# A change to a kernel

A Trainium2 kernel in Tile. Each change is traced through the code before it is run; then its result is given, and at the end why.

## The inputs

From the reference program:

~~~python
D_MODEL = 2048
BATCH = 1
SEQ = 512
DEPTH = 1
FOX_HEAD_DIM = 128
FOX_WIDTH = D_MODEL // 2
FOX_HEADS = FOX_WIDTH // FOX_HEAD_DIM
RWKV_HEAD_DIM = 64
RWKV_WIDTH = D_MODEL // 2
RWKV_HEADS = RWKV_WIDTH // RWKV_HEAD_DIM
DECAY_LORA = max(32, int(round(D_MODEL ** 0.5 * 1.8 / 32)) * 32)
AAA_LORA = max(32, int(round(D_MODEL ** 0.5 * 1.8 / 32)) * 32)
Q_BLOCK = 128
RMS_EPS = 1e-6
GN_EPS = 64e-5
L2_EPS = 1e-12
FOX_SIZES = (FOX_WIDTH, FOX_WIDTH, FOX_WIDTH, FOX_WIDTH, FOX_HEADS)
RWKV_SIZES = (RWKV_WIDTH, RWKV_WIDTH, RWKV_WIDTH, RWKV_WIDTH, DECAY_LORA, AAA_LORA)
FOX_COLS = sum(FOX_SIZES)
RWKV_COLS = sum(RWKV_SIZES)
IN_COLS = FOX_COLS + RWKV_COLS + 2 * D_MODEL
kernel_name = "fox_rwkv7_gated_parallel_hybrid"
_drawn_inputs = setup_inputs
def setup_inputs(seed: int = 0) -> dict:
    key = jax.random.key(seed)
    ks = jax.random.split(key, 20)
    n = jax.random.normal
    L, D = DEPTH, D_MODEL
    return {
        "x": n(ks[0], (BATCH, SEQ, D), jnp.float32),
        "norm_gain": 1.0 + 0.05 * n(ks[1], (L, D), jnp.float32),
        "w_in": n(ks[2], (L, D, IN_COLS), jnp.float32) * D ** -0.5,
        "fox_forget_bias": 3.0 + 0.5 * n(ks[3], (L, FOX_HEADS), jnp.float32),
        "rwkv_shift_mix": jax.random.uniform(ks[4], (L, RWKV_COLS), jnp.float32),
        "rwkv_w0": jax.random.uniform(ks[5], (L, RWKV_WIDTH), jnp.float32, -6.5, -1.5),
        "rwkv_w2": n(ks[6], (L, DECAY_LORA, RWKV_WIDTH), jnp.float32) * 0.5 * DECAY_LORA ** -0.5,
        "rwkv_a0": 0.1 * n(ks[7], (L, RWKV_WIDTH), jnp.float32),
        "rwkv_a2": n(ks[8], (L, AAA_LORA, RWKV_WIDTH), jnp.float32) * AAA_LORA ** -0.5,
        "rwkv_k_k": 0.85 + 0.05 * n(ks[9], (L, RWKV_WIDTH), jnp.float32),
        "rwkv_k_a": 1.0 + 0.05 * n(ks[10], (L, RWKV_WIDTH), jnp.float32),
        "rwkv_r_k": -0.04 + 0.02 * n(ks[11], (L, RWKV_HEADS, RWKV_HEAD_DIM), jnp.float32),
        "rwkv_ln_w": 1.0 + 0.05 * n(ks[12], (L, RWKV_WIDTH), jnp.float32),
        "rwkv_ln_b": 0.02 * n(ks[13], (L, RWKV_WIDTH), jnp.float32),
        "w_proj_fox": n(ks[14], (L, FOX_WIDTH, D), jnp.float32) * FOX_WIDTH ** -0.5,
        "w_proj_rwkv": n(ks[15], (L, RWKV_WIDTH, D), jnp.float32) * RWKV_WIDTH ** -0.5,
        "w_out": n(ks[16], (L, D, D), jnp.float32) * D ** -0.5,
        "final_norm_gain": 1.0 + 0.05 * n(ks[17], (D,), jnp.float32),
    }
def setup_inputs(seed=0):
    import zlib
    import numpy as np
    out = dict(_drawn_inputs(seed))
    spreads = {}
    factors = {'rwkv_w2': 8.0,
     'rwkv_a0': 6.271,
     'rwkv_k_k': 4.531,
     'rwkv_k_a': 4.337,
     'rwkv_r_k': 4.888,
     'rwkv_ln_w': 4.73,
     'rwkv_ln_b': 8.0}
    for name, (base, spread) in spreads.items():
        noise = np.random.default_rng([zlib.crc32(name.encode()), seed]).standard_normal(out[name].shape)
        drawn = base * np.exp(spread * noise) if base else spread * noise
        out[name] = __import__('jax').numpy.asarray(drawn.astype(out[name].dtype))
    for name, factor in factors.items():
        out[name] = (out[name] * factor).astype(out[name].dtype)
    return out
~~~

## The kernel

This version passes the check below. Parts that the changes do not touch are left out, as marked.

~~~python
import math
from contextlib import ExitStack
import concourse.bass as bass
import concourse.tile as tile
from concourse import mybir
from concourse.masks import make_identity
from concourse._compat import with_exitstack
F32 = mybir.dt.float32
F32R = mybir.dt.float32r
AF = mybir.ActivationFunctionType
ALU = mybir.AluOpType
AX = mybir.AxisListType
PSUM = bass.MemoryType.PSUM
DRAM = bass.MemoryType.DRAM
P = 128
D = 2048
T = 512
KC = D // P
NP = 8
NH = 8
CH = 64
NC = T // CH
LORA = 96
FW = 1024
RW0 = 4 * FW + NH
GA0 = RW0 + 4 * FW + 2 * LORA
GB0 = GA0 + D
RMS_EPS = 1e-6
GN_EPS = 64e-5
L2_EPS = 1e-12
DECAY = math.exp(-0.5)
BIG = 3.0e38
R_MU, R_MUW, R_MUA, R_W0, R_A0, R_KK, R_KA, R_RK, R_LNW, R_LNB = 0, 32, 33, 34, 42, 50, 58, 66, 74, 82
RS = 4
HP = 300
HF = 100
HV = 300
BB = 2
AHEAD = 8
SQ2 = 6
SQ3 = 14
RAWS = 5
LAG = {"in": 3.57, "vt0": 11.25, "vt": 1.47, "sc0": 9.77, "sc": 8.02, "bt": 1.78, "inv": 5.04, "sub": 42.0, "gp": 2.84, "ch": 1.31, "z": 1.2, "sa": 1.6, "st": 2.01, "gn": 3.3, "gv": 1.42, "f0": 4.37, "f1": 2.11, "f2": 11.56, "f3": 3.14, "f4": 4.67, "f5": 16.0, "f6": 1.12}
@with_exitstack
def hybrid_layer(
    ctx: ExitStack,
    tc: tile.TileContext,
    x, norm_gain, w_in, fox_forget_bias, rwkv_shift_mix, rwkv_w0, rwkv_w2, rwkv_a0, rwkv_a2,
    rwkv_k_k, rwkv_k_a, rwkv_r_k, rwkv_ln_w, rwkv_ln_b, w_proj_fox, w_proj_rwkv, w_out,
    final_norm_gain, out,
):
    nc = tc.nc
    V, S, G, PE = nc.vector, nc.scalar, nc.gpsimd, nc.tensor
    x = x[0]
    out = out[0]
    w_in = w_in[0]
    const = ctx.enter_context(tc.tile_pool(name="const", bufs=1))
    dram = ctx.enter_context(tc.tile_pool(name="dram", bufs=1, space=DRAM))
    hpool = ctx.enter_context(tc.tile_pool(name="hpool", bufs=1, reuse_waits="tile"))
    wpool = ctx.enter_context(tc.tile_pool(name="wpool", bufs=1))
    psm = ctx.enter_context(tc.tile_pool(name="psm", bufs=1, space=PSUM))
    clock = [0.0]
    class Worker:
        def __init__(self, gen, after):
            self.gen, self.after, self.ready, self.done = gen, after, clock[0], False
        def runnable(self):
            return not self.done and all(w is None or w.done for w in self.after)
        def step(self):
            try:
                self.ready = clock[0] + next(self.gen)
            except StopIteration:
                self.done = True
    workers = []
    def spawn(gen, after=(), first=True):
        w = Worker(gen, after)
        workers.insert(0, w) if first else workers.append(w)
        return w
    def step_one(force=False):
        live = [w for w in workers if w.runnable()]
        ready = [w for w in live if w.ready <= clock[0]]
        if not ready and force and live:
            ready = [min(live, key=lambda w: w.ready)]
            clock[0] = max(clock[0], ready[0].ready)
        if ready:
            ready[0].step()
            workers[:] = [w for w in workers if not w.done]
        return bool(ready)
    def drive(main):
        for item in main:
            if item == "wait":
                step_one(force=True)
            while step_one():
                pass
        while workers:
            step_one(force=True)
    def until(cond):
        while not cond():
            yield "wait"
    def mm(out, lhsT, rhs, start=True, stop=True, **kw):
        n = 1
        for d in rhs.shape[1:]:
            n *= d
        if rhs.dtype == F32R:
            clock[0] += max(n, 256) / 2370
        else:
            clock[0] += max(4 * n, {128: 514, 64: 230, 32: 150}.get(lhsT.shape[-1], 514)) / 2370
        PE.matmul(out, lhsT=lhsT, rhs=rhs, start=start, stop=stop, **kw)
    def tr(out, in_):
        clock[0] += 0.107
        PE.transpose(out, in_, ident)
    def ps_mm(name):
        return psm.tile([P, T], F32, tag="mm", bufs=2, name=name)
    def ps_ms(name):
        return psm.tile([P, T], F32, tag="ms", bufs=3, name=name)
    def ps_y(name):
        return psm.tile([P, T], F32, tag="y", bufs=1, name=name)
    def ps_ch(name):
        return psm.tile([P, 2, CH], F32, tag="ch", bufs=2, name=name)
    ctx.enter_context(tc.manual_schedule(engines={mybir.EngineType.PE, mybir.EngineType.SP}))
    ident = const.tile([P, P], F32, name="ident")
    make_identity(nc, ident)
    xload = ExitStack()
    xpool = xload.enter_context(tc.tile_pool(name="xpool", bufs=1))
    start = ExitStack()
    start.enter_context(tc.manual_schedule(engines={mybir.EngineType.Activation, mybir.EngineType.DVE}))
    eps_rms = const.tile([P, 1], F32, name="eps_rms")
    V.memset(eps_rms, RMS_EPS)
    junk = xpool.tile([P, D], F32, name="junk")
    S.activation(junk[:, 0:1], eps_rms, AF.Sqrt)
    grow = xpool.tile([KC, P], F32, name="grow")
    G.dma_start(grow, norm_gain.rearrange("o (r c) -> (o r) c", c=P))
    xts = [xpool.tile([P, D], F32, tag="xt", bufs=4, name=f"x_{tb}") for tb in range(4)]
    def load_x(eng, tb, hf):
        cols = slice(hf * 1024, (hf + 1) * 1024)
        eng.dma_start(xts[tb][:, cols], x[tb * P:(tb + 1) * P, cols])
# ... lines 136 to 138 left out
    prow = xpool.tile([P, P], F32, name="prow")
    V.memset(prow, 0.0)
    flat = lambda a: a.rearrange("o (r c) -> (o r) c", c=P)
    def load_params():
        nc.sync.dma_start(prow[R_MU:R_MU + 32, :], flat(rwkv_shift_mix[:, 0:4 * FW]))
        nc.sync.dma_start(prow[R_MUW:R_MUW + 1, 0:LORA], rwkv_shift_mix[:, 4 * FW:4 * FW + LORA])
        nc.sync.dma_start(prow[R_MUW:R_MUW + 1, LORA:LORA + NH], fox_forget_bias)
        nc.sync.dma_start(prow[R_MUA:R_MUA + 1, 0:LORA], rwkv_shift_mix[:, 4 * FW + LORA:4 * FW + 2 * LORA])
        for r0, src in ((R_W0, rwkv_w0), (R_A0, rwkv_a0), (R_KK, rwkv_k_k), (R_KA, rwkv_k_a),
                        (R_LNW, rwkv_ln_w), (R_LNB, rwkv_ln_b)):
            nc.sync.dma_start(prow[r0:r0 + 8, :], flat(src))
        nc.sync.dma_start(prow[R_RK:R_RK + 8, :], rwkv_r_k.rearrange("o (r e) c -> (o r) (e c)", e=2))
    eps_gn = const.tile([P, 1], F32, name="eps_gn")
    V.memset(eps_gn, GN_EPS)
    hhi = hpool.tile([P, KC, T], F32R, tag="hi", name="hhi")
    hlo = hpool.tile([P, KC, T], F32R, tag="lo", name="hlo")
    sss = [xpool.tile([P, 4], F32, name=f"ss_{tb}") for tb in range(4)]
    def norm_rows(tb, scale=True):
        xt, ss = xts[tb], sss[tb]
        for hf in range(2):
            S.activation(junk[:, 0:1024], xt[:, hf * 1024:(hf + 1) * 1024], AF.Square, accum_out=ss[:, hf:hf + 1])
        V.tensor_tensor(ss[:, 0:1], ss[:, 0:1], ss[:, 1:2], ALU.add)
        S.activation(ss[:, 2:3], ss[:, 0:1], AF.Sqrt, bias=eps_rms, scale=1.0 / D)
        V.reciprocal(ss[:, 3:4], ss[:, 2:3])
        if scale:
            scale_rows(tb)
    def scale_rows(tb):
        xt, ss = xts[tb], sss[tb]
        for q in range(4):
            sl = slice(q * 512, (q + 1) * 512)
            V.tensor_scalar(xt[:, sl], xt[:, sl], ss[:, 3:4], None, ALU.mult)
    def turn(hf, j):
        t = slice(256 * hf, 256 * hf + 256)
        n = j // 2 % 5
        pt = (ps_ms if n < 3 else ps_mm if n < 4 else ps_y)(f"xT_{hf}_{j}")
        for i in range(2):
            for b in range(2):
# ... lines 176 to 182 left out
    HK = 4
# ... lines 184 to 186 left out
    def load_raw(name, srcs, nk, M):
        raw = wpool.tile([P, nk, M], F32, tag="raw", bufs=RAWS, name=f"raw_{name}")
        for off, src in srcs:
            nc.sync.dma_start(raw[:, :, off:off + src.shape[1]], src.rearrange("(k p) m -> p k m", p=P))
        return raw
    def next_piece():
        i = used[0]
        used[0] += 1
        while len(raws) < min(i + (RAWS + 1 if i > 3 else 4), len(pieces)):
            raws.append(load_raw(*pieces[len(raws)]))
        split_pieces(i + (3 if i > 3 else 1))
        got = parts[i]
        parts[i] = None
        return got
    def split_pieces(n):
        while len(parts) < min(n, len(pieces)):
# ... lines 203 to 205 left out
            whi = wpool.tile([P, nk, M], F32R, tag="whi", bufs=4, name=f"whi_{name}")
            wlo = wpool.tile([P, nk, M], F32R, tag="wlo", bufs=4, name=f"wlo_{name}")
# ... lines 208 to 214 left out
    def add_tile(name, srcs, M=P, nk=KC):
        spec[name] = (M, nk)
        for k0 in range(0, nk, HK):
            pieces.append((f"{name}_{k0}", [(o, s[k0 * P:(k0 + HK) * P, :]) for o, s in srcs], HK, M))
    def product(ps, name, hi, lo):
        M, nk = spec[name]
        for k0 in range(0, nk, HK):
            whi, wlo = next_piece()
            for k in range(HK):
                kk = k0 + k
                mm(ps[0:M, :], whi[:, k, :], hi(kk), start=(kk == 0), stop=False)
                yield
                mm(ps[0:M, :], whi[:, k, :], lo(kk), start=False, stop=False)
                yield
                mm(ps[0:M, :], wlo[:, k, :], hi(kk), start=False, stop=(kk == nk - 1))
                yield
    def u_tile(name):
        ps = ps_mm(f"u_{name}")
        yield from product(ps, name, lambda k: hhi[:, k, :], lambda k: hlo[:, k, :])
        return ps
# ... lines 235 to 240 left out
    def add_unit(kind, i):
        if kind == "rw":
            for nm, blk in (("k", 1), ("r", 0), ("z", 3), ("v", 2)):
                c0 = RW0 + blk * FW + i * P
                add_tile(f"{nm}{i}", [(0, w_in[:, c0:c0 + P])])
        else:
            for nm, blk in (("q", 0), ("k", 1), ("v", 2), ("z", 3)):
                c0 = blk * FW + i * P
                add_tile(f"f{nm}{i}", [(0, w_in[:, c0:c0 + P])])
    for u in units:
        add_unit(*u)
    WIN = 3
# ... lines 253 to 270 left out
    gcol = xpool.tile([P, KC], F32, name="gcol")
# ... lines 272 to 277 left out
    MW = LORA + NH
    for hf in range(2):
        t = slice(256 * hf, 256 * hf + 256)
        for j in range(0, KC + AHEAD, 2):
# ... lines 282 to 294 left out
            for kk in range(j - AHEAD, j - AHEAD + 2):
                whi, wlo = wd_w[kk // 4]
                mm(ps_wd[0:MW, t], whi[:, kk % 4, :], hhi[:, kk, t], start=(kk == 0), stop=False)
                mm(ps_wd[0:MW, t], whi[:, kk % 4, :], hlo[:, kk, t], start=False, stop=False)
                mm(ps_wd[0:MW, t], wlo[:, kk % 4, :], hhi[:, kk, t], start=False, stop=(kk == KC - 1))
            if hf == 1 and j - AHEAD in (4, 8, 12):
                split_pieces(4 + (j - AHEAD) // 4)
    start.close()
    par = const.tile([P, P], F32, name="par")
# ... lines 304 to 306 left out
    par1m = const.tile([P, 34], F32, name="par1m")
    V.tensor_scalar(par1m, par[:, 0:34], -1.0, 1.0, ALU.mult, ALU.add)
    parh = const.tile([P, 16], F32, name="parh")
    V.tensor_scalar(parh, par[:, R_W0:R_W0 + 16], 0.5, None, ALU.mult)
    parka = const.tile([P, 16], F32, name="parka")
    V.tensor_scalar(parka[:, 0:8], par[:, R_KA:R_KA + 8], 0.5, None, ALU.mult)
    V.tensor_scalar(parka[:, 8:16], par[:, R_KA:R_KA + 8], -0.5, 1.0, ALU.mult, ALU.add)
    xload.close()
    cmask = const.tile([P, P], F32, name="cmask")
    G.memset(cmask, 0.0)
    G.affine_select(out=cmask, in_=cmask, compare_op=ALU.is_ge, fill=BIG, base=0, pattern=[[-1, P]], channel_multiplier=1)
    smask = const.tile([P, P], F32, name="smask")
# ... lines 319 to 325 left out
    fox = fox_stack.enter_context(tc.tile_pool(name="fox", bufs=1, reuse_waits="tile"))
    keep = fox_stack.enter_context(tc.tile_pool(name="keep", bufs=1, reuse_waits="tile"))
    KEEP = ("t0", "a", "t2", "EK")
    rw_stack = ExitStack()
    rw = rw_stack.enter_context(tc.tile_pool(name="rw", bufs=1, reuse_waits="tile"))
    vT = rw.tile([P, CH + T + CH], F32, name="vT")
    G.memset(vT[:, 0:CH], 0.0)
    G.memset(vT[:, CH + T:], 0.0)
    E1s = [rw.tile([P, NC, CH + 1], F32, name=f"E1_{i}") for i in range(2)]
    for t in E1s:
        G.memset(t[:, :, 0:1], 1.0)
    DTs = [rw.tile([P, NC, P], F32, name=f"DT_{i}") for i in range(2)]
    for t in DTs:
        G.memset(t, 0.0)
    bones = const.tile([P, P], F32R, name="bones")
    ones2 = keep.tile([P, T], F32, tag="t0", name="ones2")[:, 0:P]
# ... lines 342 to 345 left out
    def split(hi, lo, a):
        S.copy(hi, a)
        V.tensor_tensor(lo, a, hi.bitcast(F32), ALU.subtract)
    def head_sums(ps, hi, lo):
        mm(ps, bones, hi, start=True, stop=False)
        mm(ps, bones, lo, start=False, stop=True)
    delta = rw.tile([P, 8, 32], mybir.dt.bfloat16, name="delta")
    G.memset(delta, 0.0)
# ... lines 354 to 356 left out
    reset = rw.tile([P, NC, CH], mybir.dt.bfloat16, name="reset")
    G.memset(reset, 1.0)
    G.memset(reset[:, :, 0:1], 0.0)
    def shift(dst, ps, col, M=P):
        mu, mu1 = par[0:M, col:col + 1], par1m[0:M, col:col + 1]
        S.activation(dst[:, 0:1], ps[0:M, 0:1], AF.Copy, scale=mu1)
        S.activation(dst[:, 1:T], ps[0:M, 0:T - 1], AF.Copy, scale=mu)
        V.scalar_tensor_tensor(dst[:, 1:T], ps[0:M, 1:T], mu1, dst[:, 1:T], ALU.mult, ALU.add)
    wds, ads = ([const.tile([LORA, T], F32R, name=f"{n}{i}") for i in "hl"] for n in ("wd", "ad"))
    def three(ps, a, b, start=True, stop=True):
        mm(ps, a[0], b[0], start=start, stop=False)
        mm(ps, a[0], b[1], start=False, stop=False)
        mm(ps, a[1], b[0], start=False, stop=stop)
    wd = keep.tile([LORA, T], F32, tag="t2", name="wd")
    shift(wd, ps_wd, R_MUW, LORA)
    S.activation(wd, wd, AF.Tanh)
    split(*wds, wd)
    F0, F1 = LORA, LORA + NH
    fx = keep.tile([P, T], F32, tag="t0", name="fx")
    S.activation(fx[F0:F1], ps_wd[F0:F1, :], AF.Identity, bias=par[F0:F1, R_MUW:R_MUW + 1])
    fa = keep.tile([P, T], F32, tag="a", name="fa")
# ... lines 378 to 381 left out
    fo = keep.tile([P, 2, T], F32, tag="EK", name="fo")[:, 0, :]
    G.memset(fo[F0:F1], 1.0)
    fc = rw.tile([P, T], F32, tag="t3", name="fc")
    V.tensor_tensor_scan(fc[F0:F1], fo[F0:F1], fx[F0:F1], 0.0, ALU.mult, ALU.add)
    c_dram = dram.tile([NH, T], F32, name="c_dram")
    G.dma_start(c_dram, fc[F0:F1])
    oa_d = dram.tile([NH, P, T], F32, name="oa_d")
    ob_d = dram.tile([NP, P, T], F32, name="ob_d")
    def tt(eng, o, a, b, op=ALU.mult):
        eng.tensor_tensor(o, a, b, op)
    def c3(a):
        return a.rearrange("p (c t) -> p c t", t=CH)
    hs = [slice(0, 64), slice(64, 128)]
    free = {}
    made, zs = {}, {}
    def rwkv_prep(p, r, k):
        def w(tag, shape=(P, T), n=None, bufs=1, dt=F32):
            return (keep if tag in KEEP else rw).tile(list(shape), dt, tag=tag, name=f"{n or tag}_{p}", bufs=bufs)
        def col(base):
            return par[:, base + p:base + p + 1]
        v = vT[:, CH:CH + T]
        E1, DT = E1s[p % 2], DTs[p % 2]
        lora = w("W", (LORA, 2, P), n="lora")
        nc.sync.dma_start(lora[:, 0, :], rwkv_w2[0][:, p * P:(p + 1) * P])
        nc.sync.dma_start(lora[:, 1, :], rwkv_a2[0][:, p * P:(p + 1) * P])
        lo2 = [w("lora", (LORA, 2, P), dt=F32R, n="lora_h"), w("Wt", (LORA, 2, P), dt=F32R, n="lora_l")]
        split(*lo2, lora)
        ksq = w("t2", n="ksq")
        S.activation(ksq, k, AF.Square, scale=col(R_KK))
        khi, klo = w("t3", n="khi", dt=F32R), w("t0", n="klo", dt=F32R)
        split(khi, klo, ksq)
        yield LAG["in"]
        psk = ps_ms(f"kn_{p}")
        head_sums(psk, khi, klo)
        ps = ps_ms(f"lw_{p}")
        three(ps, [l[:, 0, :] for l in lo2], wds)
        t0 = w("t0", n="tz")
        S.activation(t0, ps, AF.Tanh, bias=parh[:, p:p + 1], scale=0.5)
        V.tensor_scalar(t0, t0, -0.5 * DECAY, -0.5 * DECAY, ALU.mult, ALU.add)
        V.tensor_tensor_scan(t0, reset.rearrange("p c t -> p (c t)"), t0, 0.0, ALU.mult, ALU.add)
        S.activation(E1[:, :, 1:CH + 1], c3(t0), AF.Exp)
        EK = w("EK", (P, 2, T))
        E2, kp = EK[:, 0, :], EK[:, 1, :]
        S.activation(E2, t0, AF.Exp, scale=-1.0)
        ps = ps_ms(f"la_{p}")
        three(ps, [l[:, 1, :] for l in lo2], ads)
        a = w("a")
        S.activation(a, ps, AF.Tanh, bias=parh[:, 8 + p:9 + p], scale=0.5)
        S.activation(kp, a, AF.Identity, bias=parka[:, 8 + p:9 + p], scale=parka[:, p:p + 1])
        G.tensor_scalar(a, a, 0.5, 0.5, ALU.mult, ALU.add)
        tt(V, kp, kp, k)
        t3 = w("t3", n="kn")
        S.activation(t3, psk, AF.Sqrt)
        V.tensor_scalar(t3, t3, L2_EPS, None, ALU.max)
        for q4 in range(RS):
            sl = slice(q4 * T // RS, (q4 + 1) * T // RS)
            V.reciprocal(t3[:, sl], t3[:, sl])
        kk = t3
        V.scalar_tensor_tensor(kk, k, col(R_KK), t3, ALU.mult, ALU.mult)
        AR = w("AR", (P, NC, 2 * CH), bufs=2)
        V.scalar_tensor_tensor(AR[:, :, 0:CH], c3(kk), -1.0, E1[:, :, 0:CH], ALU.mult, ALU.mult)
        tt(V, AR[:, :, CH:], c3(r), E1[:, :, 1:CH + 1])
        BK = w("BK", (P, NC, 2 * CH))
        tt(G, kk, kk, a)
        for q in range(2):
            h = hs[q]
            tt(V, BK[h, :, 64 - 64 * q:128 - 64 * q], c3(kp)[h], c3(E2)[h])
        for q in range(2):
            h = hs[q]
            tt(V, BK[h, :, 64 * q:64 * q + 64], c3(kk)[h], c3(E2)[h])
        t2 = w("t2", n="rkk")
        V.scalar_tensor_tensor(t2, r, col(R_RK), kp, ALU.mult, ALU.mult)
        rhi, rlo = w("t0", n="rhi", dt=F32R), w("t3", n="rlo", dt=F32R)
        split(rhi, rlo, t2)
        free["rk"] = p
        yield LAG["vt0"]
        while free.get("vin", -1) < p:
            yield 1.0
        SV, AV = w("SV", (P, NC, 2, CH), bufs=2), w("AV", (P, NC, 2, CH), bufs=2)
        for w0 in (0, 4, 8):
            ps = ps_ms(f"vt_{p}_{w0}").rearrange("p (c t) -> p c t", c=4)
            n = min(4, 9 - w0)
            for i in range(n):
                tr(ps[:, i, :], vT[:, (w0 + i) * CH:(w0 + i) * CH + P])
            n0 = min(n, 8 - w0)
            if n0 > 0:
                S.copy(SV[64:128, w0:w0 + n0, 0, :], ps[64:128, 0:n0, 0:64])
            s1 = 1 if w0 == 0 else 0
            S.copy(SV[0:64, w0 + s1 - 1:w0 + n - 1, 1, :], ps[0:64, s1:n, 64:128])
            yield LAG["vt"]
        ps = ps_ms(f"bn_{p}")
        head_sums(ps, rhi, rlo)
        bonus = w("bonus", bufs=BB)
        tt(V, bonus, ps, v)
        free["v"] = p
        for q in range(2):
            h = hs[1 - q]
            vm = w(f"vm{q}", (P, NC))
            V.tensor_reduce(vm[h], SV[h, :, q, :], AX.X, ALU.add)
            V.scalar_tensor_tensor(SV[h, :, q, :], vm[h].unsqueeze(2).broadcast_to([64, NC, CH]), -1.0 / 64,
                                   SV[h, :, q, :], ALU.mult, ALU.add)
            G.tensor_copy(AV[h, :, q, :], SV[h, :, q, :])
            G.memset(SV[hs[q], 0, q, :], 0.0)
        yield LAG["sc0"]
        while free.get("chain", -1) < p - 2:
            yield 1.0
        Gm = w("G", (P, NC, 2, 2, CH), bufs=2)
        mask4 = smask.rearrange("p (k t) -> p k t", k=2)[:, None].broadcast_to([P, 4, 2, CH])
        for hf in range(2):
            cs = slice(4 * hf, 4 * hf + 4)
            pss = [ps_ms(f"sc_{p}_{hf}_{q}").rearrange("p (c t) -> p c t", c=4) for q in range(2)]
            for c in range(4):
                for q in range(2):
                    h = hs[q]
                    mm(pss[q][:, c, :], BK[h, 4 * hf + c, :], AR[h, 4 * hf + c, :])
            for q in range(2):
                tt(V, Gm[:, cs, :, q, :], pss[q].rearrange("p c (k t) -> p c k t", k=2), mask4)
            yield LAG["sc"]
        l_d = dram.tile([32, 32, 32], F32, tag="l_d", bufs=2, name=f"l_d_{p}")
        for q in range(2):
            for b in range(2):
                o = 64 * q + 32 * b
                nc.sync.dma_start(l_d[16 * q + 8 * b:16 * q + 8 * b + 8].rearrange("c s t -> s c t"),
                                  Gm[o:o + 32, :, 0, q, 32 * b:32 * b + 32])
        Lt = w("EK", (P, 32, 32), n="Lt")
        for g in range(4):
            nc.sync.dma_start(Lt[32 * g:32 * g + 32], l_d)
        V.memset(Lt.rearrange("p s t -> p (s t)")[:, 0:1024:33], 1.0)
        W = w("W", (P, 8, 32))
        V.tensor_copy(W, delta)
        tmp = w("Wt", (P, 8, 32))
        for i in range(1, 32):
            tt(V, tmp[:, :, 0:i + 1], W[:, :, 0:i + 1],
               Lt[:, 0:i + 1, i].unsqueeze(1).broadcast_to([P, 8, i + 1]))
            V.tensor_reduce(W[:, :, i], tmp[:, :, 0:i + 1], AX.X, ALU.add)
        free["rw"] = p
        yield LAG["sub"]
        w_d = dram.tile([32, 4, 256], F32, tag="w_d", bufs=2, name=f"w_d_{p}")
        for g in range(4):
            nc.sync.dma_start(w_d[:, g, :], W[32 * g:32 * g + 32].rearrange("p a b -> p (a b)"))
        w_d4 = w_d.rearrange("b g (j i) -> (g j) b i", i=32)
        W1 = w("W", (P, NC, 32), n="W1")
        for q in range(2):
            nc.sync.dma_start(W1[64 * q:64 * q + 32], w_d4[:, 16 * q:16 * q + 8, :])
        for q in range(2):
            for b in range(2):
                o = 64 * q + 32 * b
                nc.sync.dma_start(DT[o:o + 32, :, o:o + 32], w_d4[:, 16 * q + 8 * b:16 * q + 8 * b + 8, :])
        A1 = w("Wt", (P, NC, 32), n="A1")
        for q in range(2):
            h = slice(64 * q, 64 * q + 32)
            V.transpose(A1[h].rearrange("p a b -> p (a b)"), W1[h].rearrange("p a b -> p (a b)"))
        yield LAG["inv"]
        while free.get("chain", -1) < p - 1:
            yield 1.0
        BT = w("BT", (P, NC, P))
        for hf in range(2):
            ps = ps_ms(f"bt_{p}_{hf}")
            for c in range(4):
                tr(ps[:, c * P:(c + 1) * P], BK[:, 4 * hf + c, :])
            S.copy(BT[:, 4 * hf:4 * hf + 4, :], ps.rearrange("p (c t) -> p c t", c=4))
            yield LAG["bt"]
        gp = ps_ms(f"gp_{p}").rearrange("p (c t) -> p c t", t=32)
        for c in range(NC):
            for q in range(2):
                h = slice(64 * q, 64 * q + 32)
                h2 = slice(64 * q + 32, 64 * q + 64)
                mm(gp[h2, c, :], Gm[h, c, 0, q, 32:64], A1[h, c, :], tile_position=(64 * q, 64 * q + 32))
        GP = w("W", (P, NC, 32), n="GP")
        for q in range(2):
            h2 = slice(64 * q + 32, 64 * q + 64)
            (V.tensor_copy if q else S.copy)(GP[h2], gp[h2, 0:NC, :])
        yield LAG["gp"]
        dp = ps_ms(f"dp_{p}").rearrange("p (c t) -> p c t", t=32)
        for c in range(NC):
            for q in range(2):
                h = slice(64 * q, 64 * q + 32)
                h2 = slice(64 * q + 32, 64 * q + 64)
                mm(dp[h, c, :], GP[h2, c, :], DT[h2, c, h2], tile_position=(64 * q + 32, 64 * q))
        for q in range(2):
            h = slice(64 * q, 64 * q + 32)
            (V.tensor_copy if q else S.copy)(DT[h, :, 64 * q + 32:64 * q + 64], dp[h, 0:NC, :])
            S.copy(Gm[hs[q], :, 0, q, :], AR[hs[q], :, 0:CH])
        made[p] = (AR, BT, DT, SV, AV, Gm, E1, bonus)
    def rwkv_chain(p):
        def w(tag, shape=(P, T), n=None, bufs=1, dt=F32):
            return (keep if tag in KEEP else rw).tile(list(shape), dt, tag=tag, name=f"{n or tag}_{p}", bufs=bufs)
        def col(base):
            return par[:, base + p:base + p + 1]
        AR, BT, DT, SV, AV, Gm, E1, bonus = made.pop(p)
        yield LAG["ch"]
        for c in range(NC):
            with tc.high_priority(offset=HP):
                zp = ps_ch(f"z_{p}_{c}")
                mm(zp, Gm[:, c, 0].rearrange("p q t -> p (q t)"), SV[:, c])
                zt = w("zt", (P, CH), bufs=2)
                V.tensor_copy(zt[hs[0]], zp[hs[0], 0, :])
                S.copy(zt[hs[1]], zp[hs[1], 1, :])
                pre = w("pre", (P, CH))
                if c < NC - 1:
                    for q in range(2):
                        S.activation(pre[hs[q]], SV[hs[q], c, q, :], AF.Copy, scale=E1[hs[q], c, CH:CH + 1])
            yield LAG["z"]
            with tc.high_priority(offset=HP):
                sa = ps_ch(f"sa_{p}_{c}")
                mm(sa[:, 0, :], DT[:, c, :], zt)
                V.tensor_copy(AV[hs[0], c, 0, :], sa[hs[0], 0, :])
                S.copy(AV[hs[1], c, 1, :], sa[hs[1], 0, :])
            yield LAG["sa"]
            if c < NC - 1:
                with tc.high_priority(offset=HP):
                    st = ps_ch(f"st_{p}_{c}")
                    mm(st, BT[:, c, :], AV[:, c])
                    for q in range(2):
                        V.scalar_tensor_tensor(SV[hs[q], c + 1, q, :], st[hs[q], q, :], E1[hs[q], c, CH:CH + 1],
                                               pre[hs[q]], ALU.mult, ALU.add)
                yield LAG["st"]
        y = psm.tile([P, NC, CH], F32, tag="y", bufs=1, name=f"y_{p}")
        for c in range(NC):
            for q in range(2):
                mm(y[hs[q], c, :], SV[hs[q], c, q, :], AR[hs[q], c, CH:], start=(c == 0), stop=False,
                   skip_group_check=True)
        for c in range(NC):
            for q in range(2):
                mm(y[hs[q], c, :], AV[:, c, q, :], Gm[:, c, 1, q, :], start=False, stop=(c == NC - 1),
                   skip_group_check=True)
        yield LAG["st"]
        free["chain"] = p
        z = zs.pop(p)
        with tc.high_priority(offset=HV):
            yf = y.rearrange("p c t -> p (c t)")
            ysq = ps_ms(f"ysq_{p}")
            S.activation(ysq, yf, AF.Square)
            yhi, ylo = w("y", n="yhi", dt=F32R), w("y2", n="ylo", dt=F32R)
            split(yhi, ylo, ysq)
        yield LAG["gv"]
        ps = ps_ms(f"yv_{p}")
        head_sums(ps, yhi, ylo)
        t3 = w("y2", n="ysd")
        S.activation(t3, ps, AF.Sqrt, bias=eps_gn, scale=1.0 / 64)
        for q4 in range(RS):
            sl = slice(q4 * T // RS, (q4 + 1) * T // RS)
            V.reciprocal(t3[:, sl], t3[:, sl])
        t2 = w("y")
        tt(V, t2, yf, t3)
        S.activation(t2, t2, AF.Identity, bias=col(R_LNB), scale=col(R_LNW))
        tt(V, t2, t2, bonus, ALU.add)
        t3 = w("y2", n="zt")
        S.activation(t3, z, AF.Tanh, scale=0.5)
        V.scalar_tensor_tensor(z, t3, 1.0, z, ALU.add, ALU.mult)
        V.scalar_tensor_tensor(t2, t2, 0.5, z, ALU.mult, ALU.mult)
        G.dma_start(ob_d[p], t2)
    SCALE = 1.0 / math.sqrt(P)
    def fox_head(h, ins):
        def w(tag, shape=(P, T), n=None, bufs=1):
            return fox.tile(list(shape), F32, tag=tag, name=f"{n or tag}_{h}", bufs=bufs)
        q, k, v, z = ins
        cb = w("fcb")
        nc.sync.dma_start(cb, c_dram[h:h + 1, :].broadcast_to([P, T]))
        yield LAG["f0"]
        pT = [w(f"fpT{b}", (P, T - b * P)) for b in range(4)]
        st = w("fst", (P, 4, 4))
        prs = [None] * 4
        def logits(i):
            with tc.high_priority(offset=HF):
                n = (i + 1) * P
                ps = ps_ms(f"fl_{h}_{i}")
                three(ps[:, 0:n], [a[:, i * P:n] for a in q], [a[:, 0:n] for a in k])
                prs[i] = pr = w("fpr", n=f"pr{i}", bufs=2)
                V.scalar_tensor_tensor(pr[:, 0:n], ps[:, 0:n], SCALE, cb[:, 0:n], ALU.mult, ALU.subtract)
                tt(V, pr[:, i * P:n], pr[:, i * P:n], cmask, ALU.subtract)
                V.tensor_reduce(st[:, i, 0:1], pr[:, 0:n], AX.X, ALU.max)
                V.tensor_scalar(st[:, i, 1:2], st[:, i, 0:1], -1.0, None, ALU.mult)
                S.activation(pr[:, 0:n], pr[:, 0:n], AF.Exp, bias=st[:, i, 1:2], accum_out=st[:, i, 2:3])
                V.reciprocal(st[:, i, 3:4], st[:, i, 2:3])
                S.activation(pr[:, 0:n], pr[:, 0:n], AF.Copy, scale=st[:, i, 3:4])
        def probs(i):
            with tc.high_priority(offset=HF):
                n = (i + 1) * P
                ps = ps_ms(f"fpt_{h}_{i}")
                for b in range(i + 1):
                    tr(ps[:, b * P:(b + 1) * P], prs[i][:, b * P:(b + 1) * P])
                for b in range(i + 1):
                    S.copy(pT[b][:, (i - b) * P:(i - b + 1) * P], ps[:, b * P:(b + 1) * P])
        logits(0)
        logits(1)
        yield LAG["f1"]
        ps = ps_ms(f"fvt_{h}")
        for b in range(4):
            tr(ps[:, b * P:(b + 1) * P], v[:, b * P:(b + 1) * P])
        vt = v
        S.copy(vt, ps)
        yield LAG["f2"]
        probs(0)
        logits(2)
        yield LAG["f3"]
        probs(1)
        logits(3)
        yield LAG["f4"]
        probs(2)
        yield LAG["f5"]
        probs(3)
        yield LAG["f6"]
        ps = ps_ms(f"fo_{h}")
        for b in range(4):
            mm(ps[:, b * P:], vt[:, b * P:(b + 1) * P], pT[b], start=(b == 0), stop=(b == 3))
        V.scalar_tensor_tensor(z, ps, 0.5, z, ALU.mult, ALU.mult)
        G.dma_start(oa_d[h], z)
    def fox_unit(i):
        yield from until(lambda: free.get("fox", -1) >= i - 1)
        ins = [[fox.tile([P, T], F32R, tag=f"f{nm}{x}", name=f"f{nm}{x}_{i}") for x in "hl"] for nm in "qk"]
        ins += [fox.tile([P, T], F32, tag=f"f{nm}", name=f"f{nm}_{i}") for nm in "vz"]
        for nm, dst in zip("qkvz", ins):
            ps = yield from u_tile(f"f{nm}{i}")
            if nm == "z":
                S.activation(dst, ps, AF.Tanh, scale=0.5)
                V.scalar_tensor_tensor(dst, dst, 1.0, ps, ALU.add, ALU.mult)
            elif nm == "v":
                S.copy(dst, ps)
            else:
                split(*dst, ps)
        def run(i=i, ins=ins):
            yield from fox_head(i, ins)
            free["fox"] = i
        spawn(run(), first=False)
    def stage1():
        ps = yield from u_tile("ad")
        ad = keep.tile([LORA, T], F32, tag="t2", name="ad")
        shift(ad, ps, R_MUA, LORA)
        split(*ads, ad)
        prep = chain = chain2 = None
        ins = {}
        for kind, i in units:
            if kind == "rw":
                for nm, blk in (("k", 1), ("r", 0), ("z", 3), ("v", 2)):
                    ps = yield from u_tile(f"{nm}{i}")
                    if nm == "k":
                        yield from until(lambda: free.get("rk", -1) >= i - 1)
                    if nm == "v":
                        yield from until(lambda: free.get("v", -1) >= i - 1)
                        dst = vT[:, CH:CH + T]
                    else:
                        dst = rw.tile([P, T], F32, tag=nm, bufs=2 if nm == "z" else 1, name=f"{nm}_{i}")
                        ins[nm] = dst
                    shift(dst, ps, R_MU + blk * 8 + i)
                    if nm == "r":
                        prep = spawn(rwkv_prep(i, ins["r"], ins["k"]), after=[prep, chain2])
                        chain2 = chain
                        chain = spawn(rwkv_chain(i), after=[prep, chain])
                    if nm == "z":
                        zs[i] = dst
                free["vin"] = i
            else:
                yield from fox_unit(i)
        yield from until(lambda: free.get("rw", -1) == 7)
        mg_stack = ExitStack()
        parts = {}
        def branch(br, src):
            ohi, olo = [], []
            for i in range(8):
                if br == 0:
                    o = mg.tile([P, T], F32, tag="oraw", bufs=4, name=f"oraw_{br}_{i}")
                    nc.sync.dma_start(o, src[i])
                else:
                    o = raw1[i]
                hi = mg.tile([P, T], F32R, tag="osp", bufs=16, name=f"ohi_{br}_{i}")
                S.copy(hi, o)
                lo = mg.tile([P, T], F32R, tag="osp", bufs=16, name=f"olo_{br}_{i}")
                V.tensor_tensor(lo, o, hi.bitcast(F32), ALU.subtract)
                ohi.append(hi)
                olo.append(lo)
            parts[br] = (ohi, olo)
        sgs = {}
        raw1 = []
        for n in range(len(merge) + WIN):
            if n == WIN:
                yield from fox_unit(7)
            if n < len(merge):
                br, j = merge[n][0:2]
                ps = yield from u_tile(f"g{br}_{j}")
                sgs[n] = keep.tile([P, T], F32, tag=KEEP[n % 4], name=f"sg_{br}_{j}")
                S.activation(sgs[n], ps, AF.Tanh, scale=0.5)
            if n >= WIN:
                br, j = merge[n - WIN][0:2]
                if n == WIN:
                    yield from until(lambda: chain.done)
                    rw_stack.close()
                    mg = mg_stack.enter_context(tc.tile_pool(name="mg", bufs=1, reuse_waits="tile"))
                    m_all = mg.tile([P, KC, T], F32, name="m_all")
                    branch(0, ob_d)
                if n - WIN == KC // 2:
                    yield from until(lambda: free["fox"] == 7)
                    raw1 = [fox.tile([P, T], F32, tag=t, name=f"raw1_{t}")
                            for t in ("fqh", "fql", "fkh", "fkl", "fv", "fz", "fcb", "fpT0")]
# ... lines 776 to 779 left out
                ohi, olo = parts[br]
                sg = sgs.pop(n - WIN)
                ps = ps_mm(f"p{br}_{j}")
                yield from product(ps, f"p{br}_{j}", lambda k: ohi[k], lambda k: olo[k])
                if br == 0:
                    V.scalar_tensor_tensor(m_all[:, j, :], sg, 1.0, ps, ALU.add, ALU.mult)
                else:
                    V.scalar_tensor_tensor(sg, sg, 1.0, ps, ALU.add, ALU.mult)
                    tt(V, m_all[:, j, :], m_all[:, j, :], sg, ALU.add)
        mhi = hpool.tile([P, KC, T], F32R, tag="hi", name="mhi")
        mlo = hpool.tile([P, KC, T], F32R, tag="lo", name="mlo")
# ... lines 791 to 799 left out
    fin = ctx.enter_context(tc.tile_pool(name="fin", bufs=1, reuse_waits="tile"))
    gain2 = fin.tile([P, D], F32, name="gain2")
    G.dma_start(gain2, final_norm_gain.unsqueeze(0).broadcast_to([P, D]))
    xo = []
    for tb in range(4):
        t = fin.tile([P, D], F32, tag="xo", bufs=4, name=f"xo_{tb}")
        G.dma_start(t, x[tb * P:(tb + 1) * P, :])
        xo.append(t)
    fst = fin.tile([P, 4, 8], F32, name="fst2")
    def banks(n):
        if n % 2 == 0:
            return [ps_mm(f"o_{n}_0"), ps_mm(f"o_{n}_1"), ps_ms(f"o_{n}_2"), ps_ms(f"o_{n}_3")]
        return [ps_ms(f"o_{n}_0"), psm.tile([P, T], F32, tag="y", bufs=1, name=f"o_{n}_1"),
                psm.tile([P, T], F32, tag="ch", bufs=2, name=f"o_{n}_2"),
                psm.tile([P, T], F32, tag="ch", bufs=2, name=f"o_{n}_3")]
    def out_mm(ps, t, kk, whi, wlo):
        ts = slice(t * P, (t + 1) * P)
        mm(ps, mhi[:, kk, ts], whi, start=(kk == 0), stop=False)
        mm(ps, mhi[:, kk, ts], wlo, start=False, stop=False)
        mm(ps, mlo[:, kk, ts], whi, start=False, stop=(kk == KC - 1))
    def residual(ps, t, n):
        o = xo[t][:, n * 512:(n + 1) * 512]
        tt(V, o, ps, o, ALU.add)
        junk = fin.tile([P, 512], F32, tag="junk", bufs=2, name=f"fj_{n}_{t}")
        S.activation(junk, o, AF.Square, accum_out=fst[:, t, n:n + 1])
        if n < 3:
            tt(G, o, o, gain2[:, n * 512:(n + 1) * 512])
        if n == 2:
            V.tensor_reduce(fst[:, t, 4:5], fst[:, t, 0:3], AX.X, ALU.add)
            V.tensor_scalar(fst[:, t, 5:6], fst[:, t, 4:5], 1.0 / D, RMS_EPS, ALU.mult, ALU.add)
    late = []
    def load_late(k):
        raw = load_raw(f"l{k}", [(0, out_rows(k, 3))], 1, 512)
        hi = fin.tile([P, 1, 512], F32R, name=f"lhi_{k}")
        S.copy(hi, raw)
        lo = fin.tile([P, 1, 512], F32R, name=f"llo_{k}")
        V.tensor_tensor(lo, raw, hi.bitcast(F32), ALU.subtract)
        late.append((hi, lo))
    for n in range(4):
        pss = banks(n)
        for kk in range(KC if n < 3 else KC // 2):
# ... lines 841 to 867 left out
_INS = ['x', 'norm_gain', 'w_in', 'fox_forget_bias', 'rwkv_shift_mix', 'rwkv_w0', 'rwkv_w2', 'rwkv_a0', 'rwkv_a2',
        'rwkv_k_k', 'rwkv_k_a', 'rwkv_r_k', 'rwkv_ln_w', 'rwkv_ln_b', 'w_proj_fox', 'w_proj_rwkv', 'w_out',
        'final_norm_gain']
_OUTS = [((1, 512, 2048), 'float32')]
def kernel(**inputs):
# ... lines 873 to 879 left out
    for name in _INS:
        a = _np.ascontiguousarray(inputs[name])
        arrays[f"in_{name}_dram"] = a
        args.append(nc.dram_tensor(f"in_{name}_dram", a.shape, _mybir.dt.from_np(a.dtype), kind="ExternalInput").ap())
    for i, (shape, dtype) in enumerate(_OUTS):
        dt = _mybir.dt.from_np(_np.dtype(dtype))
        args.append(nc.dram_tensor(f"out_{i}_dram", shape, dt, kind="ExternalOutput").ap())
# ... lines 887 to 892 left out
~~~

## The check

Each version is built for the chip and then run in the instruction-level simulator with its race detector on. The run must end, and the outputs must be finite and agree with the reference within bounds. A version can fail by a data race, a semaphore race, a deadlock, NaN or inf, wrong values, a read of memory that it has not written, or a refusal by the build. The simulator fills memory that was never written with NaN and refuses most reads of bytes that still belong to an earlier tile. Tile gives a tile its slot at its first write; tiles of one tag take their slots in the order in which the code first writes them, while other ready work may be reordered; a deadlock over slots is found when the kernel is built.

## Change 1, to the kernel above

~~~diff
--- before.py
+++ after.py
@@ -39,8 +39,8 @@
 AHEAD = 8
 SQ2 = 6
 SQ3 = 14
-RAWS = 5
-LAG = {"in": 3.57, "vt0": 11.25, "vt": 1.47, "sc0": 9.77, "sc": 8.02, "bt": 1.78, "inv": 5.04, "sub": 42.0, "gp": 2.84, "ch": 1.31, "z": 1.2, "sa": 1.6, "st": 2.01, "gn": 3.3, "gv": 1.42, "f0": 4.37, "f1": 2.11, "f2": 11.56, "f3": 3.14, "f4": 4.67, "f5": 16.0, "f6": 1.12}
+RAWS = 4
+LAG = {"in": 3.57, "vt0": 11.25, "vt": 1.47, "sc0": 5.0, "sc": 8.02, "bt": 1.78, "inv": 5.04, "sub": 42.0, "gp": 2.84, "ch": 1.31, "z": 1.2, "sa": 1.6, "st": 2.01, "gn": 3.3, "gv": 1.42, "f0": 4.37, "f1": 2.11, "f2": 11.56, "f3": 3.14, "f4": 4.67, "f5": 16.0, "f6": 1.12}
 @with_exitstack
 def hybrid_layer(
     ctx: ExitStack,
@@ -61,8 +61,8 @@
     psm = ctx.enter_context(tc.tile_pool(name="psm", bufs=1, space=PSUM))
     clock = [0.0]
     class Worker:
-        def __init__(self, gen, after):
-            self.gen, self.after, self.ready, self.done = gen, after, clock[0], False
+        def __init__(self, gen, after, rank):
+            self.gen, self.after, self.ready, self.done, self.rank = gen, after, clock[0], False, rank
         def runnable(self):
             return not self.done and all(w is None or w.done for w in self.after)
         def step(self):
@@ -71,9 +71,10 @@
             except StopIteration:
                 self.done = True
     workers = []
-    def spawn(gen, after=(), first=True):
-        w = Worker(gen, after)
-        workers.insert(0, w) if first else workers.append(w)
+    def spawn(gen, after=(), rank=9):
+        w = Worker(gen, after, rank)
+        workers.append(w)
+        workers.sort(key=lambda w: w.rank)
         return w
     def step_one(force=False):
         live = [w for w in workers if w.runnable()]
@@ -394,17 +395,19 @@
     hs = [slice(0, 64), slice(64, 128)]
     free = {}
     made, zs = {}, {}
-    def rwkv_prep(p, r, k):
+    def rwkv_front(p, r, k):
         def w(tag, shape=(P, T), n=None, bufs=1, dt=F32):
             return (keep if tag in KEEP else rw).tile(list(shape), dt, tag=tag, name=f"{n or tag}_{p}", bufs=bufs)
         def col(base):
             return par[:, base + p:base + p + 1]
         v = vT[:, CH:CH + T]
-        E1, DT = E1s[p % 2], DTs[p % 2]
-        lora = w("W", (LORA, 2, P), n="lora")
+        E1 = E1s[p % 2]
+        while free.get("bk", -1) < p - 1:
+            yield 1.0
+        lora = w("lora", (LORA, 2, P))
         nc.sync.dma_start(lora[:, 0, :], rwkv_w2[0][:, p * P:(p + 1) * P])
         nc.sync.dma_start(lora[:, 1, :], rwkv_a2[0][:, p * P:(p + 1) * P])
-        lo2 = [w("lora", (LORA, 2, P), dt=F32R, n="lora_h"), w("Wt", (LORA, 2, P), dt=F32R, n="lora_l")]
+        lo2 = [w("lora_h", (LORA, 2, P), dt=F32R), w("lora_l", (LORA, 2, P), dt=F32R)]
         split(*lo2, lora)
         ksq = w("t2", n="ksq")
         S.activation(ksq, k, AF.Square, scale=col(R_KK))
@@ -441,23 +444,16 @@
         AR = w("AR", (P, NC, 2 * CH), bufs=2)
         V.scalar_tensor_tensor(AR[:, :, 0:CH], c3(kk), -1.0, E1[:, :, 0:CH], ALU.mult, ALU.mult)
         tt(V, AR[:, :, CH:], c3(r), E1[:, :, 1:CH + 1])
-        BK = w("BK", (P, NC, 2 * CH))
         tt(G, kk, kk, a)
-        for q in range(2):
-            h = hs[q]
-            tt(V, BK[h, :, 64 - 64 * q:128 - 64 * q], c3(kp)[h], c3(E2)[h])
-        for q in range(2):
-            h = hs[q]
-            tt(V, BK[h, :, 64 * q:64 * q + 64], c3(kk)[h], c3(E2)[h])
         t2 = w("t2", n="rkk")
         V.scalar_tensor_tensor(t2, r, col(R_RK), kp, ALU.mult, ALU.mult)
-        rhi, rlo = w("t0", n="rhi", dt=F32R), w("t3", n="rlo", dt=F32R)
+        rhi, rlo = w("t0", n="rhi", dt=F32R), w("a", n="rlo", dt=F32R)
         split(rhi, rlo, t2)
         free["rk"] = p
         yield LAG["vt0"]
         while free.get("vin", -1) < p:
             yield 1.0
-        SV, AV = w("SV", (P, NC, 2, CH), bufs=2), w("AV", (P, NC, 2, CH), bufs=2)
+        SV = w("SV", (P, NC, 2, CH), bufs=2)
         for w0 in (0, 4, 8):
             ps = ps_ms(f"vt_{p}_{w0}").rearrange("p (c t) -> p c t", c=4)
             n = min(4, 9 - w0)
@@ -480,11 +476,22 @@
             V.tensor_reduce(vm[h], SV[h, :, q, :], AX.X, ALU.add)
             V.scalar_tensor_tensor(SV[h, :, q, :], vm[h].unsqueeze(2).broadcast_to([64, NC, CH]), -1.0 / 64,
                                    SV[h, :, q, :], ALU.mult, ALU.add)
-            G.tensor_copy(AV[h, :, q, :], SV[h, :, q, :])
             G.memset(SV[hs[q], 0, q, :], 0.0)
+        made[p] = (AR, kk, kp, E2, SV, E1, bonus)
+    def rwkv_back(p):
+        def w(tag, shape=(P, T), n=None, bufs=1, dt=F32):
+            return (keep if tag in KEEP else rw).tile(list(shape), dt, tag=tag, name=f"{n or tag}_{p}", bufs=bufs)
+        AR, kka, kp, E2, SV, E1, bonus = made.pop(p)
+        DT = DTs[p % 2]
+        BK = w("BK", (P, NC, 2 * CH))
+        for q in range(2):
+            h = hs[q]
+            tt(V, BK[h, :, 64 - 64 * q:128 - 64 * q], c3(kp)[h], c3(E2)[h])
+        for q in range(2):
+            h = hs[q]
+            tt(V, BK[h, :, 64 * q:64 * q + 64], c3(kka)[h], c3(E2)[h])
+        free["bk"] = p
         yield LAG["sc0"]
-        while free.get("chain", -1) < p - 2:
-            yield 1.0
         Gm = w("G", (P, NC, 2, 2, CH), bufs=2)
         mask4 = smask.rearrange("p (k t) -> p k t", k=2)[:, None].broadcast_to([P, 4, 2, CH])
         for hf in range(2):
@@ -503,7 +510,7 @@
                 o = 64 * q + 32 * b
                 nc.sync.dma_start(l_d[16 * q + 8 * b:16 * q + 8 * b + 8].rearrange("c s t -> s c t"),
                                   Gm[o:o + 32, :, 0, q, 32 * b:32 * b + 32])
-        Lt = w("EK", (P, 32, 32), n="Lt")
+        Lt = w("Lt", (P, 32, 32))
         for g in range(4):
             nc.sync.dma_start(Lt[32 * g:32 * g + 32], l_d)
         V.memset(Lt.rearrange("p s t -> p (s t)")[:, 0:1024:33], 1.0)
@@ -514,7 +521,6 @@
             tt(V, tmp[:, :, 0:i + 1], W[:, :, 0:i + 1],
                Lt[:, 0:i + 1, i].unsqueeze(1).broadcast_to([P, 8, i + 1]))
             V.tensor_reduce(W[:, :, i], tmp[:, :, 0:i + 1], AX.X, ALU.add)
-        free["rw"] = p
         yield LAG["sub"]
         w_d = dram.tile([32, 4, 256], F32, tag="w_d", bufs=2, name=f"w_d_{p}")
         for g in range(4):
@@ -534,6 +540,10 @@
         yield LAG["inv"]
         while free.get("chain", -1) < p - 1:
             yield 1.0
+        AV = w("AV", (P, NC, 2, CH))
+        for q in range(2):
+            h = hs[1 - q]
+            G.tensor_copy(AV[h, :, q, :], SV[h, :, q, :])
         BT = w("BT", (P, NC, P))
         for hf in range(2):
             ps = ps_ms(f"bt_{p}_{hf}")
@@ -703,13 +713,13 @@
         def run(i=i, ins=ins):
             yield from fox_head(i, ins)
             free["fox"] = i
-        spawn(run(), first=False)
+        spawn(run())
     def stage1():
         ps = yield from u_tile("ad")
         ad = keep.tile([LORA, T], F32, tag="t2", name="ad")
         shift(ad, ps, R_MUA, LORA)
         split(*ads, ad)
-        prep = chain = chain2 = None
+        front = back = chain = chain2 = None
         ins = {}
         for kind, i in units:
             if kind == "rw":
@@ -725,15 +735,16 @@
                         ins[nm] = dst
                     shift(dst, ps, R_MU + blk * 8 + i)
                     if nm == "r":
-                        prep = spawn(rwkv_prep(i, ins["r"], ins["k"]), after=[prep, chain2])
+                        front = spawn(rwkv_front(i, ins["r"], ins["k"]), after=[front, chain2], rank=2)
+                        back = spawn(rwkv_back(i), after=[front, back], rank=1)
                         chain2 = chain
-                        chain = spawn(rwkv_chain(i), after=[prep, chain])
+                        chain = spawn(rwkv_chain(i), after=[back, chain], rank=0)
                     if nm == "z":
                         zs[i] = dst
                 free["vin"] = i
             else:
                 yield from fox_unit(i)
-        yield from until(lambda: free.get("rw", -1) == 7)
+        yield from until(lambda: free.get("bk", -1) == 7)
         mg_stack = ExitStack()
         parts = {}
         def branch(br, src):
~~~

### Trace

1. The hunks in order.
   - `RAWS` 5→4 (tag `raw`), and `LAG["sc0"]` 9.77→5.0.
   - `Worker` gains `rank`. `spawn` appends and sorts by rank instead of inserting first.
   - `rwkv_prep` becomes `rwkv_front`: new wait on `free["bk"]`, and own tags `lora`, `lora_h`, `lora_l`.
   - BK writes leave the front; `rlo` moves from tag `t3` to `a`; AV leaves.
   - `made[p]` gets a 7-tuple. `rwkv_back` pops it, writes BK and sets `free["bk"]`. The `chain < p - 2` wait goes.
   - Lt moves from `EK` to its own tag; `free["rw"]` goes; AV is made late with one buffer.
   - The fox spawn takes the default rank. stage1 spawns front, back and chain, and the merge waits on `bk == 7`.

2. Does the raw ring still work with four slots? At `next_piece` i > 3 the loads reach `i + RAWS + 1`, now i+5 tiles, so the newest is piece i+4 in the slot of piece i. `split_pieces(i + 3)` in call i-1 already split up to piece i+1.
   - i=0: four raws, pieces 0..3 in slots 0..3. i=1..3: one load each, pieces 4, 5 and 6.
   - i=4: pieces 4..8. Piece 8 takes the slot of 4, and `split_pieces(4 + ...)` split 4, 5 and 6 in the `hf == 1` loop.
   - i=100: piece 104 takes the slot of 100, split in call 98.
   - At the end `len(pieces)` caps the loads.

   The body of `split_pieces` and the start-up loads are partly left out, so nothing is built on them. `load_late` tiles wait for the split of a tile four back, and that split needs no later late tile.

3. Space, in bytes per partition. Raw: one buffer less, 4·128·4 = 2048 saved. AV: one buffer less, 8·2·64·4 = 4096 saved. Lt: 32·32·4 = 4096 added. `lora`: one 1024 buffer becomes three, 2048 added. `W` and `Wt` keep their 1024 from the 8×32 tiles. The net is 6144 - 6144 = 0 while `rw` is open, and `EK` keeps its 4096 for E2/kp.

4. Who writes the names used in the back? `made[p] = (AR, kk, kp, E2, SV, E1, bonus)` is popped in the same order, with `kka` = `kk` after `tt(G, kk, kk, a)`. The end of the back still stores `(AR, BT, DT, SV, AV, Gm, E1, bonus)`, all bound locally. Back p runs after front p, and chain p after back p, so each pop finds its own tuple. `c3`, `hs`, `delta` and `smask` come from outside, and `col` and `v` are not used there.

5. kk, kp and E2 now live across a generator boundary in one-buffer tags `t3` and `EK`. Can front p+1 overwrite them? Its first writes to `t3` (khi) and `EK` come after `while free.get("bk", -1) < p - 1`, read for its own index. Back p sets `bk` after its four BK writes, so the last readers are written first. For p=0, -1 < -1 is false and nothing waits. Within one front, `rlo` in `t3` would have claimed kk's slot. It now sits in `a`, whose last reader is the GPSIMD multiply already written. khi and klo are read by `psk` earlier.

6. Two-buffer items without the removed wait: at spawn i, `chain2` is the chain of i-2, so front i starts only once chain i-2 is done, and back i follows front i. AR, SV, Gm, bonus, E1s[p%2] and DTs[p%2] all reuse the slot of p-2, whose last readers are in chain p-2. For p=2 that is chain 0, for p=7 chain 5. The removed wait is covered.

7. AV with one buffer: is slot p-1 still needed when AV p is written? The copy stands after `while free.get("chain", -1) < p - 1`, and the chain sets that after the y matmuls, AV's last readers. The copy takes `SV[hs[1-q], :, q]`, the centred value half. The memset and the chain write only `SV[hs[q], ...]`, so the late copy reads the same numbers. Each `AV[:, c]` has one half from this copy and the other from `sa` before the `st` matmul reads it, so no byte is unwritten. AV is SBUF on GPSIMD, which is legal.

8. BK, BT, W, Wt and Lt are one-buffer tags used only in the back. Back p waits for back p-1, so BK p follows the transposes of BK p-1 and W p follows GP p-1. The Lt DMA follows the last tensor_tensor of p-1, and the diagonal memset still comes after the DMA. The BK operands start on the same 64-partition half for both inputs, so the two-quadrant hang which the Trainium skill gives on the VectorE page does not arise.

9. Can the generators wait in a ring? Front p+1 needs `bk` p; back p needs front p and back p-1; back p-1 needs chain p-2; chain p-2 needs back p-2. Indices only fall. Front p needs `vin` p. Main reaches it after its waits on `rk` p-1 and `v` p-1, both set in front p-1. No ring.

10. PSUM tag `ms` has three slots. In the front, psk, lw and la are three at once with no yield between, and in the back two `sc` tiles. Every consumer is written in the step that makes the tile, so other workers never find one half used. The outputs they need are free by steps 5 to 7.

11. Tag `z` has two buffers, and nothing explicit holds z_i behind chain i-2. If chain i-2's PE work came after k_{i+1}, z_i would hold one `mm` bank until then and PE would have only the other. The looser `rk` gate makes this a question.
   - Main: an input tile is 48·512/2370 = 10.4, so an rw plus fox pair is about 83. Other PE work adds about 25, giving 108.
   - Front to chain: about 27 to the end of the front. Back: 5+16+42+5+3.6+2.8 = 75. Chain: about 43. Together about 145 after r_i.
   - z_{i+2} comes near 226 if units alternate.

   The order of `units` is left out. The back's 75 is shorter than the old prep's 98, so chains tend to finish earlier. No cycle appears, but this rests on timing.

12. The merge wait: sg tiles take tags t0, a, t2 and EK after `bk == 7`. rhi/rlo of 7 were read by the bonus head sums, rkk by `split`, and EK by BK 7. Lt is no longer in EK, which makes the earlier wait sound. `rw_stack.close()` still waits for `chain.done`, and that implies back 7.

13. Rank order: the sort is stable and spawns come only from main, so the list is not altered under a step. It changes interleaving only, and data order still comes from Tile's semaphores.

14. Weighing: no certain fault was found. The riskiest new access is back p's read of kk and kp/E2 in one-buffer tags while front p+1 is live, closed by `while free.get("bk", -1) < p - 1`. The remaining doubt is a slot deadlock on `z`. The forecast is a pass.

Verdict before the run: it passes the check (chance of passing: 82 in 100).

### Result

The version passed the check.

## Why change 1 passed

A near version deadlocked:

~~~text
DeadlockException: Deadlock detected!
Tile rlo_1_1371 (needed by I-1373, InstTensorTensor from kernel.py::349) is waiting for a slot of tag 't3' of pool 'rw' (bufs=1); all of that tag's slots are held by kn_1_1356.
Tile BK_1_1822 (needed by I-1823, InstTensorTensor from kernel.py::392) is waiting for a slot of tag 'BK' of pool 'rw' (bufs=1); all of that tag's slots are held by BK_0_1061.
Tile SV_2_2707 (needed by I-2780, InstMemset from kernel.py::479) is waiting for a slot of tag 'SV' of pool 'rw' (bufs=2); all of that tag's slots are held by SV_0_1007, SV_1_1511.
[cut]
~~~

From that version to this one:

~~~diff
--- before.py
+++ after.py
@@ -448,5 +448,5 @@
         t2 = w("t2", n="rkk")
         V.scalar_tensor_tensor(t2, r, col(R_RK), kp, ALU.mult, ALU.mult)
-        rhi, rlo = w("t0", n="rhi", dt=F32R), w("t3", n="rlo", dt=F32R)
+        rhi, rlo = w("t0", n="rhi", dt=F32R), w("a", n="rlo", dt=F32R)
         split(rhi, rlo, t2)
         free["rk"] = p
~~~

The tightest place is the split of the prep. `kk`, in the single-buffer tag `t3`, is now read last by `rwkv_back`, at the `c3(kka)` write into BK, yet the front makes `rlo` after it.

The near version put `rlo` in `t3`, and its message gives the first links: rlo_1 waits for kn_1, and BK_1 waits for BK_0. kn_1 is released only by the BK_1 writes. BK_0 is released only by back 0's `tr(ps[:, c * P:(c + 1) * P], BK[:, 4 * hf + c, :])`. PE runs in written order, by the `manual_schedule` line. Front 1 can run during back 0's `sub` lag, so its `head_sums(ps, rhi, rlo)` likely stands before those transposes and waits for rlo_1. The printed part of the message does not name this PE link. SV_2, waiting on SV_0 and SV_1, is likely only downstream.

`w("a", n="rlo", dt=F32R)` breaks the ring. The last reader of `a` is `tt(G, kk, kk, a)`, earlier in the same front. The earlier passing kernel could keep `t3` because its BK writes preceded `rlo`, and `after=[prep, chain2]` put the whole of prep 0, transposes included, before prep 1.

The rule, from the task text and the message: a tile needs a free slot at its first write, and the holder's last reader must be reachable without it.

On a chip. No chip run of this version is shown, and a pass in the simulator leaves that open.

The trace in hindsight. The forecast was right. Step 5 decided it, seeing that `rlo` in `t3` "would have claimed kk's slot" and that `a` is free. It treated this as an overwrite, and step 9 looked for rings only among generator waits, so the slot and PE ring was not traced.

Step 8 is false in "used only in the back": `rwkv_chain` reads BT in `mm(st, BT[:, c, :], AV[:, c])`. BT p is kept behind it by `while free.get("chain", -1) < p - 1`. Step 11 is false in "= 75": its terms sum to 74.4.

Step 2's "i=4: pieces 4..8" clashes with 4, 5 and 6 being split earlier: by the printed loop in `next_piece`, i=1..3 load 4, 5 and 6, and i=4 only 7 and 8. Step 11 guessed the order of `units`. The pass settles the `z` and raw slot doubts for this build.

To carry over. When a generator is split so that a later part reads a single-buffer tile, check every later tile of that tag in the earlier part: follow the slot to its last reader, and through the in-order PE stream, for a ring.
